# A change to a kernel

A Trainium2 kernel in raw Bass. Each change is traced through the code before it is run; then its result is given, and at the end why.

## The inputs

From the reference program:

~~~python
D_MODEL = 2048
BATCH = 1
SEQ = 512
DEPTH = 1
DEC_BATCH = 8
DEC_SEQ = 1
PAST_LEN = 256
PAGE_SIZE = 128
HEAD_DIM = 64
N_HEADS = 16
D_ATTN = N_HEADS * HEAD_DIM
D_CONV = D_MODEL - D_ATTN
CONV_W = 3
DIL_STEPS = 128
DILATIONS = (1, 4, 16)
WINDOWS = tuple(DIL_STEPS * d for d in DILATIONS)
W_MAX = max(WINDOWS)
N_BUCKETS = 32
MAX_EXACT = N_BUCKETS // 2
MAX_DIST = W_MAX
D_FF = ((8 * D_MODEL + 2) // 3 + 255) // 256 * 256
D_PLE = 256
EPS = 1e-6
SPLITS = [D_ATTN, 2 * D_ATTN, 3 * D_ATTN, 3 * D_ATTN + D_CONV, 3 * D_ATTN + 2 * D_CONV]
D_IN = 3 * D_ATTN + 3 * D_CONV
kernel_name = "hymba_dilated_swa_shortconv_step"
_drawn_inputs = setup_inputs
def setup_inputs(seed: int = 0) -> dict:
    key = jax.random.key(seed)
    ks = jax.random.split(key, 24)
    f32 = jnp.float32
    nrm = lambda k, shape, s=1.0: jax.random.normal(k, shape, f32) * s
    gain = lambda k, shape: 1.0 + 0.05 * jax.random.normal(k, shape, f32)
    L_buf = min(W_MAX, PAST_LEN)
    return {
        "x_prompt": nrm(ks[0], (BATCH, SEQ, D_MODEL)),
        "x_sample": nrm(ks[1], (DEC_BATCH, DEC_SEQ, D_MODEL)),
        "p_prompt": nrm(ks[2], (DEPTH, BATCH, SEQ, D_PLE)),
        "p_sample": nrm(ks[3], (DEPTH, DEC_BATCH, DEC_SEQ, D_PLE)),
        "cache_k": nrm(ks[4], (DEPTH, DEC_BATCH, L_buf, N_HEADS, HEAD_DIM)),
        "cache_v": nrm(ks[5], (DEPTH, DEC_BATCH, L_buf, N_HEADS, HEAD_DIM)),
        "state_conv": nrm(ks[6], (DEPTH, DEC_BATCH, CONV_W - 1, D_CONV)),
        "rel_bias": nrm(ks[7], (N_BUCKETS, N_HEADS), 0.5),
        "g_mix": gain(ks[8], (DEPTH, D_MODEL)),
        "w_in": nrm(ks[9], (DEPTH, D_MODEL, D_IN), D_MODEL ** -0.5),
        "q_norm": gain(ks[10], (DEPTH, HEAD_DIM)),
        "k_norm": gain(ks[11], (DEPTH, HEAD_DIM)),
        "conv_w": nrm(ks[12], (DEPTH, CONV_W, D_CONV), CONV_W ** -0.5),
        "g_attn_out": gain(ks[13], (DEPTH, D_ATTN)),
        "g_conv_out": gain(ks[14], (DEPTH, D_CONV)),
        "w_out": nrm(ks[15], (DEPTH, D_ATTN + D_CONV, D_MODEL), (D_ATTN + D_CONV) ** -0.5),
        "g_ffn": gain(ks[16], (DEPTH, D_MODEL)),
        "w_gate": nrm(ks[17], (DEPTH, D_MODEL, D_FF), D_MODEL ** -0.5),
        "w_up": nrm(ks[18], (DEPTH, D_MODEL, D_FF), D_MODEL ** -0.5),
        "w_down": nrm(ks[19], (DEPTH, D_FF, D_MODEL), D_FF ** -0.5),
        "g_ple": gain(ks[20], (DEPTH, D_MODEL)),
        "w_ple_gate": nrm(ks[21], (DEPTH, D_MODEL, D_MODEL), D_MODEL ** -0.5),
        "w_ple_proj": nrm(ks[22], (DEPTH, D_PLE, D_MODEL), D_PLE ** -0.5),
    }
def setup_inputs(seed=0):
    import zlib
    import numpy as np
    out = dict(_drawn_inputs(seed))
    spreads = {}
    factors = {'g_ple': 21.502}
    for name, (base, spread) in spreads.items():
        noise = np.random.default_rng([zlib.crc32(name.encode()), seed]).standard_normal(out[name].shape)
        drawn = base * np.exp(spread * noise) if base else spread * noise
        out[name] = __import__('jax').numpy.asarray(drawn.astype(out[name].dtype))
    for name, factor in factors.items():
        out[name] = (out[name] * factor).astype(out[name].dtype)
    return out
~~~

## The kernel

This version passes the check below. Parts that the changes do not touch are left out, as marked.

~~~python
from contextlib import ExitStack
import numpy as np
import concourse.bass as bass
from concourse import mybir
F32 = mybir.dt.float32
F32R = mybir.dt.float32r
ALU = mybir.AluOpType
ACT = mybir.ActivationFunctionType
X = mybir.AxisListType.X
P = 128
D_MODEL, SEQ, DEC, PAST = 2048, 512, 8, 256
HEADS, HD = 16, 64
# ... lines 13 to 17 left out
EPS = 1e-6
MASKED = -1e30
T = SEQ + DEC
HALF = T // 2
KT = D_MODEL // P
KA = D_ATTN // P
KC = D_CONV // P
QB = SEQ // P
# ... lines 26 to 35 left out
KCACHE = PAST // P
# ... lines 37 to 45 left out
G_UNITS = 7 * PAIRS
U_D = U_G + G_UNITS
# ... lines 48 to 56 left out
T_GATE = T_PLE + KT
ROWS = dict(mix=0, ffn=KT, ple=2 * KT, attn=3 * KT, conv=3 * KT + KA, taps=3 * KT + KA + KC)
# ... lines 59 to 74 stand in the diff
def bucket_table():
    dist = SEQ - 1 - np.arange(BIAS_W)
# ... lines 77 to 89 left out
class Span:
    def __init__(self, first, per=0, turn=0):
        assert first % HILO == 0 and per % HILO == 0
        self.first, self.per, self.turn = first, per, turn
    def count(self, u):
        return self.turn * self.per + (self.first + u + 1)
    def landed(self, u):
        first = self.first - G_UNITS if self.first >= U_D else self.first
        return self.turn * (16 * self.per // RAW) + 16 * ((first + u) // RAW + 1)
def build(nc, x_prompt, x_sample, p_prompt, p_sample, cache_k, cache_v, state_conv, rel_bias, g_mix,
# ... lines 100 to 111 left out
    def sem(name):
        return ctx.enter_context(nc.semaphore(name))
# ... lines 114 to 118 left out
    cols = sb("cols", [P, N_ROWS])
    ident = sb("ident", [P, P])
    ones = sb("ones", [P, P])
    rstd = sb("rstd", [P, T])
    gsq = sb("gsq", [P, T])
    tmp = sb("tmp", [P, 4, T])
# ... lines 125 to 129 left out
    res, act_t, acc_h = tmp[:, 0:2, :], tmp[:, 2, :], tmp[:, 3, :]
    lower = ExitStack()
    slots_a = sb("slots_a", [P, KT // 2, 2, T], F32R, lower)
    hid = sb("hid", [P, KT, T], scope=lower)
# ... lines 134 to 137 left out
    acc_conv, acc_attn = sums[:, 0, :], sums[:, 1, :]
    rstd_attn = acc_conv
    mix = ExitStack()
# ... lines 141 to 157 left out
    kv = sb("kv", [P, DEC * KCACHE, P], scope=mix)
# ... lines 159 to 165 left out
    p_cols = sb("p_cols", [P, 3, 2 * DEC], scope=mix)
# ... lines 167 to 169 left out
    x_nat = sb("x_nat", [P, QB, D_MODEL], scope=start)
    xs_nat = sb("xs_nat", [DEC, D_MODEL], scope=start)
# ... lines 172 to 191 left out
    last = ExitStack()
# ... lines 193 to 208 left out
    after = ExitStack()
# ... lines 210 to 219 left out
    def mixed(t):
        return (slots_c if t < KT // 2 else slots_a)[:, t % (KT // 2), :, :]
# ... lines 222 to 234 left out
    aux = ctx.enter_context(nc.psum_tensor("aux", [P, 4, 512], F32))
    BANK_S, BANK_D, BANK_T, BANK_O = range(4)
    def halves(tile):
        return tile.rearrange("p (h t) -> p h t", h=2)
    def bank(at):
# ... lines 240 to 248 stand in the diff
    s_unit = sem("unit_multiplied")
    s_read = sem("product_read")
    s_x = sem("operand_tile_split")
    s_xhi = sem("operand_hi_written")
    l_rows, l_xs, l_table, l_state = sem("rows_landed"), sem("xs_landed"), sem("table_landed"), sem("state_landed")
    l_x = [sem(f"x_landed{g}") for g in range(PIECES)]
    l_mix = sem("mix_gain_landed")
    s_const, s_tr0, s_cp0, s_xt = sem("constants"), sem("start_transposed"), sem("start_copied"), sem("xt_copied")
    s_xsq, s_vk = sem("x_squared"), sem("first_vk_scaled")
# ... lines 258 to 260 left out
    s_sq, s_ssq, s_root, s_inv = sem("squared"), sem("heads_summed"), sem("root_ready"), sem("inverse_ready")
# ... lines 262 to 265 left out
    s_ident, s_sqs, s_zero, s_pad = (sem("identity_cleared"), sem("squares_step"), sem("squares_cleared"),
# ... lines 267 to 273 left out
    l_kc, l_vc, l_row = sem("cached_k_landed"), sem("cached_v_landed"), sem("row_bias_landed")
    s_qb, s_mul, s_key, s_str, s_row, s_sexp, s_pc, s_spv, s_out = (
# ... lines 276 to 284 stand in the diff
    l_f = [sem(f"hidden_landed{c}") for c in range(CHUNKS)]
# ... lines 286 to 295 left out
    FIRST = Span(0)
    block = ctx.enter_context(nc.Block())
    @block.sync
    def _(sp):
        def load(at, u, w, k0, nk, col, width=P):
            if not (at.first + u < RAW):
                sp.wait_ge(s_wlo, at.count(u) - RAW)
                sp.sem_inc(s_freed, 1)
# ... lines 304 to 316 stand in the diff
            with sp.Fori(0, 2) as i:
# ... lines 318 to 328 left out
        def block_pair(i, first=False, last=False):
# ... lines 330 to 349 left out
        block_pair(0, first=True)
# ... lines 351 to 394 left out
    def _(pe):
        mm = nc.tensor.matmul
        def unit(at, u, operand, tiles, slot, first, last, ready=None, between=None):
            pe.wait_ge(s_wlo, at.count(u))
            for n, kt in enumerate(tiles):
# ... lines 400 to 409 left out
                for h in range(2):
                    mm(acc[:, slot, h, 0:HALF], w_h, x[:, 1, h * HALF:(h + 1) * HALF], start=False, stop=False)
                for h in range(2):
                    done = mm(acc[:, slot, h, 0:HALF], w_l, x[:, 0, h * HALF:(h + 1) * HALF], start=False, stop=end)
# ... lines 414 to 426 stand in the diff
                if pair_of == 0:
# ... lines 428 to 476 left out
            if g == 7:
                pe.wait_ge(s_row, 5 * a + 5)
                mm(aux[:, BANK_D, KCACHE * 2 * DEC:(KCACHE + 1) * 2 * DEC], ones[0:2 * DEC, :], new_diag[:, :],
                   start=True, stop=True)
                for t in range(KCACHE):
# ... lines 482 to 506 stand in the diff
                pe.wait_ge(s_read, 6 * j + 3)
                nc.tensor.transpose(aux[0:DEC, BANK_O, 0:P], v_t[:, SEQ:T], ident[:, :])
                for b in range(QB):
# ... lines 510 to 515 stand in the diff
                nc.tensor.transpose(aux[0:DEC, BANK_O, P:2 * P], k_t[:, SEQ:T], ident[:, :])
                nc.tensor.transpose(aux[0:DEC + 2, BANK_O, 2 * P:3 * P], u_t[:, SEQ:SEQ + 2 + DEC], ident[:, :])
                for b in range(QB):
                    done = nc.tensor.transpose(aux[:, BANK_T, b * P:(b + 1) * P], k_t[:, b * P:(b + 1) * P], ident[:, :])
                done.then_inc(s_nat, 1)
        def pair(at, j, a):
            for g in range(PAIR_UNITS):
                n = g // 2
                if a is None and g == 1:
                    small_inputs()
                if g % 2 == 0 and (a is not None or n >= 2):
                    pe.wait_ge(s_read, 6 * j + (n - 1))
                if a is None and g == 2:
                    pe.wait_ge(s_cp0, 5)
                unit(at, g, mixed, range(g % 2 * KU, (g % 2 + 1) * KU), n % 2, g % 2 == 0, g % 2 == 1,
                     (s_x, g * KU + 1) if a is None and g < 2 else None,
# ... lines 532 to 539 stand in the diff
        def transpose_x(t):
            if t % XP == 0:
                pe.wait_ge(l_x[t // XP], 16)
            if t >= 4:
                pe.wait_ge(s_xt, t - 3)
# ... lines 545 to 576 left out
        at = Span(U_CONV)
        for i in range(KT):
            pe.wait_ge(s_read, T_CONV + i - 1)
            unit(at, i, mixed, range(KC), i % 2, True, True, (s_x, KT + 1) if i == 0 else None)
            if i == 0:
                pe.wait_ge(s_sqs, SQ_CONV)
                pe.wait_ge(s_root, 2 * KA)
                pe.wait_ge(s_natsb, 5 * KA)
                mm(aux[:, BANK_D, 0:HALF], ones[:, :], acc_conv[:, 0:HALF], start=True, stop=True)
                mm(aux[:, BANK_O, 0:HALF], ones[:, :], acc_conv[:, HALF:T], start=True, stop=True).then_inc(s_nsum, 1)
# ... lines 587 to 593 stand in the diff
        with pe.Fori(0, 4) as i:
# ... lines 595 to 610 left out
        def gate_up(at, it, r, fresh=False):
            first = fresh and r == 0
# ... lines 613 to 618 left out
            for u in range(7):
# ... lines 620 to 634 left out
                begun = first and u in (0, 1, 3)
# ... lines 636 to 642 stand in the diff
        with pe.Fori(1, PAIRS // TURN) as it:
# ... lines 644 to 682 left out
        at = Span(U_PLE)
# ... lines 684 to 726 left out
    def _(act):
        on = nc.scalar.activation
        def split(at, u, width=UNIT):
# ... lines 730 to 733 left out
        def root_of(tile, width):
            return on(halves(tile[:, :]), aux_sum, ACT.Sqrt, bias=EPS, scale=1.0 / width)
        def attention(a, g):
            if 1 <= g <= 8:
                c = g - 1
                w = (c % QB + 1) * P
                act.wait_ge(s_pt, 8 * a + (c + 1))
                if c >= 2:
                    act.wait_ge(s_pv, 4 * a + c // 2)
                on(pthi[:, 0:c % QB + 1, c % 2, :], aux[:, BANK_T, 0:w].rearrange("p (k f) -> p k f", f=P), ACT.Copy
                   ).then_inc(s_pthi, 1)
            if g <= 7:
                w = (g % QB + 1) * P
                act.wait_ge(s_nmax, 8 * a + (g + 1))
                on(prob[:, g % 2, 0:w], prob[:, g % 2, 0:w], ACT.Exp, bias=stats[:, 0:1],
                   accum_out=stats[:, 1:2]).then_inc(s_exp, 1)
            if g == 5:
                act.wait_ge(s_row, 5 * a + 2)
                on(row[:, :], row[:, :], ACT.Exp, bias=row_stats[:, 0:1], accum_out=row_stats[:, 1:2]
                   ).then_inc(s_sexp, 1)
        def q_hi(j, fresh=False):
            act.wait_ge(s_qk, 2 * j + 2)
            if fresh:
                act.wait_ge(d_spill, 64)
            on(q_both[0][0:HD, :], q_t[0:HD, 0:SEQ], ACT.Copy)
            on(q_both[1][HD:P, :], q_t[HD:P, 0:SEQ], ACT.Copy).then_inc(s_qkhi, 1)
        def heads(j, a, g, last):
            if g == 7:
                if a is not None:
# ... lines 763 to 769 stand in the diff
                root_of(qk_rstd, HD).then_inc(s_root, 1)
                act.wait_ge(s_read, 6 * j + 3)
                on(sq[:, :], q_t[:, :], ACT.Square).then_inc(s_sq, 1)
# ... lines 773 to 779 left out
                for e in range(2):
# ... lines 781 to 789 stand in the diff
                    act.wait_ge(d_k, 16 * j)
                    act.wait_ge(d_small, 64 * j)
                on(v_nat[:, :, :], aux[:, BANK_T, :].rearrange("p (b f) -> p b f", b=QB), ACT.Copy).then_inc(s_natsb, 1)
                on(small_nat[0:DEC, 0, :], aux[0:DEC, BANK_O, 0:P], ACT.Copy).then_inc(s_natsb, 1)
                if a is not None:
# ... lines 795 to 802 stand in the diff
                    act.wait_ge(d_k, 16 * j)
                act.wait_ge(d_v, 16 * j + 16)
                act.wait_ge(s_v2, j + 1)
                on(k_nat[:, :, :], aux[:, BANK_T, :].rearrange("p (b f) -> p b f", b=QB), ACT.Copy).then_inc(s_natsb, 1)
                on(small_nat[0:DEC, 1, :], aux[0:DEC, BANK_O, P:2 * P], ACT.Copy).then_inc(s_natsb, 1)
                on(small_nat[0:DEC + 2, 2, :], aux[0:DEC + 2, BANK_O, 2 * P:3 * P], ACT.Copy).then_inc(s_natsb, 1)
        def pair(at, j, a, last=False):
            for g in range(PAIR_UNITS):
# ... lines 811 to 817 stand in the diff
                if last and g == 10:
                    act.wait_ge(s_unit, U_CONV - 1)
                    for c in range(KC - 1):
                        act.wait_ge(s_conv, c + 1)
                        conv_hi(c)
        def conv_hi(c):
            operand_hi(c, hid[:, KA + c, :], ROWS["conv"] + c).then_inc(s_xhi, 1)
        def operand_hi(m, source, gain):
# ... lines 826 to 832 stand in the diff
        act.wait_ge(s_tr0, 1)
# ... lines 834 to 854 stand in the diff
        on(bias_sb.rearrange("h (a w) -> h a w", a=2), acc[0:HEADS, 1, :, 0:BIAS_W // 2], ACT.Copy).then_inc(s_cp0, 1)
        pair(FIRST, 0, None)
# ... lines 857 to 859 left out
        at = Span(U_CONV)
# ... lines 861 to 903 left out
        def parts_hi(p):
# ... lines 905 to 910 left out
            on(hi[:, n, 6, :], parts[p % 2][:, 3, :], ACT.Copy, scale=-1.0).then_inc(s_xphi, 1)
        for i in range(KT):
# ... lines 913 to 916 left out
            if i % 2 == 1 and i // 2 < EARLY + 2:
# ... lines 918 to 923 stand in the diff
            if p + 2 < KP2:
                half_scaled(p + 2)
        def gate_up(at, it, r, fresh=False, last=False):
            i = it * 2 + r // 2
            gate_set = tmp[:, r // 2 * 2:r // 2 * 2 + 2, :]
            first = fresh and r == 0
# ... lines 930 to 988 left out
        for c in range(1, CHUNKS):
# ... lines 990 to 994 left out
            with act.Fori(0, KT // 2) as i:
# ... lines 996 to 998 left out
                for b in range(2):
                    split(at, HILO + 2 + b)
                    if c == CHUNKS - 1:
                        m = i * 2 + b
                        act.wait_ge(s_read, i * 2 + (T_PLE - KT + b + 1))
                        on(slots_b[:, bass.ds(m + 1, 1), 0, :].squeeze(1), hid[:, m, :], ACT.Copy,
                           scale=cols[:, bass.ds(m + ROWS["ple"], 1)]).then_inc(s_xhi, 1)
# ... lines 1006 to 1013 left out
        def gate(i, stored, last_turn=False):
# ... lines 1015 to 1039 left out
    def _(dve):
        V = nc.vector
        def split(at, u, width=UNIT):
# ... lines 1043 to 1045 left out
        def scaled(out, slot, by):
            return V.tensor_tensor(halves(out), acc_of(slot), halves(by[:, :]), ALU.mult)
# ... lines 1048 to 1054 stand in the diff
                dve.wait_ge(s_pthi, 8 * a + (c + 1))
                V.tensor_tensor(ptlo[:, 0:c % QB + 1, c % 2, :], aux[:, BANK_T, 0:w].rearrange("p (k f) -> p k f", f=P),
                                pthi[:, 0:c % QB + 1, c % 2, :].bitcast(F32), ALU.subtract).then_inc(s_pt2, 1)
            if g == 5 or g == 9:
                e = (g - 5) // 4
                dve.wait_ge(s_pv, 4 * a + 2 * (e + 1))
                V.tensor_copy(hid[e * HD:(e + 1) * HD, a, 0:SEQ], aux[e * HD:(e + 1) * HD, BANK_O, :]).then_inc(s_o, 1)
# ... lines 1062 to 1103 left out
            if g == 6:
# ... lines 1105 to 1107 left out
                V.tensor_scalar(row[:, :], row[:, :], row_stats[:, 2:3], None, ALU.mult).then_inc(s_row, 1)
                dve.wait_ge(s_row, 5 * a + 4)
                V.tensor_scalar(new_diag[:, :], ident[0:2 * DEC, 0:2 * DEC], row[:, PAST:PAST + 1], None,
                                ALU.mult).then_inc(s_row, 1)
# ... lines 1112 to 1135 stand in the diff
                rows, others = slice(e * HD, (e + 1) * HD), slice((1 - e) * HD, (2 - e) * HD)
                done = V.tensor_tensor(q_both[e][others, :], q_t[rows, 0:SEQ], q_both[e][rows, :].bitcast(F32),
                                       ALU.subtract)
            done.then_inc(s_qk2, 1)
        def v_lo(j):
            dve.wait_ge(s_vhi, j + 1)
            V.tensor_tensor(vlo[:, :, :], v_nat[:, :, :], vhi[:, :, :].bitcast(F32), ALU.subtract).then_inc(s_v2, 1)
# ... lines 1143 to 1148 stand in the diff
                dve.wait_ge(s_ninv, N_X)
                dve.wait_ge(s_read, 2)
                for tile in (v_t, k_t):
                    V.tensor_tensor(tile[:, :], tile[:, :], rstd[:, :], ALU.mult).then_inc(s_vk, 1)
# ... lines 1153 to 1158 stand in the diff
            if g == 3:
                dve.wait_ge(s_unit, 12 * j + 4)
                if a is None:
                    V.tensor_copy(halves(k_t[:, :]), acc_of(1)).then_inc(s_read, 1)
                else:
                    dve.wait_ge(s_nat, 2 * j)
                    scaled(k_t[:, :], 1, rstd).then_inc(s_read, 1)
            if g == 5:
# ... lines 1167 to 1169 left out
                scaled(q_t[:, :], 0, rstd).then_inc(s_read, 1)
            if g == 7:
# ... lines 1172 to 1174 left out
                scaled(conv[:, :], 1, rstd).then_inc(s_read, 1)
            if g == 9:
                dve.wait_ge(s_unit, 12 * j + 10)
# ... lines 1178 to 1183 stand in the diff
                for e in range(2):
                    rows, others = slice(e * HD, (e + 1) * HD), slice((1 - e) * HD, (2 - e) * HD)
# ... lines 1186 to 1189 left out
            if g == 10:
# ... lines 1191 to 1196 left out
                V.tensor_scalar(conv[:, :], u_t[:, 2:2 + T], tap(2), None, ALU.mult).then_inc(s_tap, 1)
                for n, t in enumerate((1, 0)):
                    dve.wait_ge(s_tap, 5 * j + (2 * n + 1))
                    V.scalar_tensor_tensor(conv[:, 0:SEQ], u_t[:, t:t + SEQ], tap(t), conv[:, 0:SEQ],
                                           ALU.mult, ALU.add).then_inc(s_tap, 1)
# ... lines 1202 to 1209 stand in the diff
                dve.wait_ge(s_read, 6 * j + 6)
                dve.wait_ge(s_tap, 5 * j + 5)
                if a is None:
                    dve.wait_ge(d_spill, 64)
                V.tensor_tensor(hid[:, j + KA, :], conv[:, :], gate_t[:, :], ALU.mult).then_inc(s_conv, 1)
        def norm_head(tile, gain, n):
            dve.wait_ge(s_root, n + 1)
# ... lines 1217 to 1221 left out
        def pair(at, j, a, last=False):
            for g in range(PAIR_UNITS):
                split(at, g + HILO)
                if a is not None:
                    attention(a, g)
                heads(j, a, g, last)
                if last and g == 10:
                    for c in range(KC - 1):
                        conv_lo(c)
        def conv_lo(c):
            dve.wait_ge(s_xhi, KT + c + 1)
            operand_lo(c, hid[:, KA + c, :], ROWS["conv"] + c).then_inc(s_x, 1)
        V.memset(ones[:, :], 1.0).then_inc(s_const, 1)
        V.memset(rel[BUCKETS:BUCKETS + 1, :], 1.0).then_inc(s_const, 1)
        V.memset(acc_conv, 0.0).then_inc(s_const, 1)
        V.memset(acc_attn, 0.0).then_inc(s_const, 1)
        for e in range(2):
            for d in range(2):
                V.memset(headsum[e * HD:(e + 1) * HD, d * HD:(d + 1) * HD], float(e == d)).then_inc(s_const, 1)
                V.memset(half_mask[e * HD:(e + 1) * HD, d:d + 1], float(e == d)).then_inc(s_const, 1)
# ... lines 1242 to 1250 stand in the diff
                split(FIRST, START_SPLITS.index(t))
        dve.wait_ge(s_const, CONSTANTS)
        pair(FIRST, 0, None)
        with dve.Fori(0, KA - 2) as a:
            pair(Span(PAIR_UNITS, PAIR_UNITS, a), a + 1, a)
# ... lines 1256 to 1262 stand in the diff
            if i == 0:
                dve.wait_ge(s_nroot, N_CONV)
                V.reciprocal(rstd[:, :], rstd[:, :]).then_inc(s_ninv, 1)
                dve.wait_ge(s_ninv, N_CONV)
            dve.wait_ge(s_unit, U_CONV + i + 1)
            if i > 0:
                dve.wait_ge(s_h, i)
            scaled(act_t[:, :], i % 2, rstd).then_inc(s_read, 1)
            dve.wait_ge(s_read, T_CONV + i + 1)
# ... lines 1272 to 1278 stand in the diff
                operand_lo(KC + t, hid[:, t, :], ROWS["attn"] + t).then_inc(s_x, 1)
            if i == KT - 1:
                dve.wait_ge(s_nroot, N_ATTN)
# ... lines 1282 to 1336 left out
        def parts_lo(p):
            hi, lo, n = x_parts(p)
            g0 = cols[:, ROWS["ffn"] + 2 * p:ROWS["ffn"] + 2 * p + 1]
            g1 = cols[:, ROWS["ffn"] + 2 * p + 1:ROWS["ffn"] + 2 * p + 2]
            dve.wait_ge(s_xphi, p + 1)
# ... lines 1342 to 1348 stand in the diff
            V.scalar_tensor_tensor(lo[:, n, 1:3, :], halves(hid[:, 2 * p + 1, :]), g1, hi[:, n, 1:3, :].bitcast(F32),
                                   ALU.mult, ALU.subtract)
# ... lines 1351 to 1356 stand in the diff
            dve.wait_ge(s_h, m + KT)
            scaled(act_t[:, :], m % 2, rstd_attn).then_inc(s_read, 1)
            dve.wait_ge(s_read, m + (T_ATTN + 1))
            V.tensor_tensor(hid[:, m, :], act_t[:, :], hid[:, m, :], ALU.add).then_inc(s_h, 1)
# ... lines 1361 to 1364 left out
            if m % 2 == 0 and 0 < m <= 2 * EARLY:
# ... lines 1366 to 1371 stand in the diff
                parts_added(p + 2)
        def hidden_last(i, gate_set):
            dve.wait_ge(s_sc, i * 2 + 2)
            dve.wait_ge(s_f, i * 3 + 1)
            V.tensor_tensor(gate_set, gate_set, up_t[:, :, :], ALU.mult).then_inc(s_f, 1)
# ... lines 1377 to 1379 left out
        def gate_up(at, it, r, fresh=False, last=False):
# ... lines 1381 to 1384 left out
            first = fresh and r == 0
# ... lines 1386 to 1507 left out
    def _(pool):
        G = nc.gpsimd
        def apart():
            pool.sem_inc(s_passed, 1)
        def add_squares(total, tile, before):
            pool.wait_ge(s_sqs, before)
            G.tensor_tensor(gsq[:, :], tile, tile, ALU.mult).then_inc(s_sqs, 1)
            pool.wait_ge(s_sqs, before + 1)
            G.tensor_tensor(total, total, gsq[:, :], ALU.add).then_inc(s_sqs, 1)
# ... lines 1517 to 1528 left out
        def attention(a):
            load_values(a)
            pool.wait_ge(s_row, 5 * a + 1)
            apart()
            load_bias(a + 1)
            pool.wait_ge(s_spv, a + 1)
            apart()
            load_keys(a + 1)
            pool.wait_ge(s_biased, 8 * a + 8)
            apart()
            load_skew(a + 1)
            pool.wait_ge(s_o, 2 * a + 2)
            pool.wait_ge(s_out, 4 * a + 4)
            add_squares(acc_attn, hid[:, a, :], 4 * a + (SQ_X + 2))
# ... lines 1543 to 1562 left out
        G.affine_select(out=ident[:, :], in_=ident[:, :], compare_op=ALU.not_equal, fill=1.0, base=0,
                        pattern=[[-1, P]], channel_multiplier=1).then_inc(s_const, 1)
        def gains(name, count, source):
            first = ROWS[name] - KT
            pool.dma_start(gain_rows[first:first + count, :], source).then_inc(l_rows, 16)
# ... lines 1568 to 1572 left out
        for name, norm in (("q", q_norm), ("k", k_norm)):
            for e in range(2):
                pool.dma_start(gain_rows[ROWS[name] - KT:ROWS[name] - KT + 1, e * HD:(e + 1) * HD], norm
                               ).then_inc(l_rows, 16)
# ... lines 1577 to 1589 stand in the diff
        def store_skew(first, last):
            shifted = bias_dram[first:last, P - 1:P - 1 + SEQ]
            shifted = bass.AP(tensor=shifted.tensor, offset=shifted.offset,
                              ap=[[BIAS_W, last - first], [-1, P], [1, SEQ]])
            pool.dma_start(skew_dram[first:last], shifted).then_inc(d_skew, 16)
        store_skew(0, 2)
        for e in range(2):
            rows = bias_dram[e:HEADS:2, PAST - 1:PAST - 1 + ROW_W]
            pool.dma_start(row_dram[:, :, e, :], rows.unsqueeze(1).broadcast_to([KA, DEC, ROW_W])).then_inc(d_rows, 16)
        load_keys(0)
        pool.wait_ge(d_rows, 32)
# ... lines 1601 to 1609 stand in the diff
            pool.dma_start(xt_dram[:, n * 4:(n + 1) * 4, :], hid[:, n * 4:(n + 1) * 4, :]).then_inc(d_spill, 16)
# ... lines 1611 to 1623 left out
        for i in range(KT):
            if i < 2:
                pool.wait_ge(s_conv, KC)
            else:
                pool.wait_ge(s_h, i - 1)
# ... lines 1629 to 1631 left out
            if i == 12:
# ... lines 1633 to 1640 stand in the diff
        for m in range(KT):
# ... lines 1642 to 1648 stand in the diff
            pool.dma_start(f_dram[:, bass.ds(i * 2, 2), 0, :], sig_t[:, :, :]).then_inc(d_fhi, 16)
            pool.dma_start(f_dram[:, bass.ds(i * 2, 2), 1, :], tmp[:, 2 * s:2 * s + 2, :]
# ... lines 1651 to 1653 left out
        def corner(it, r):
            tile = tmp[:, r // 2 * 2, 0:HALF] if r % 2 == 0 else up_t[:, 0, 0:HALF]
            pool.wait_ge(s_cp, it * 8 + (2 * r + 2))
            G.tensor_tensor(tile, tile, q1_t, ALU.add).then_inc(s_c11, 1)
# ... lines 1658 to 1671 left out
        for m in range(2, KT):
            pool.wait_ge(s_h, 2 * KT + m - 1)
            load_residual(m)
        pool.wait_ge(s_h, 3 * KT)
        pool.wait_ge(d_flo[1], 16 * (PAIRS // 4))
# ... lines 1677 to 1683 stand in the diff
        with pool.Fori(0, KT // 2) as i:
# ... lines 1685 to 1714 left out
~~~

## The check

Each version is built for the chip and then run in the instruction-level simulator with its race detector on. The run must end, and the outputs must be finite and agree with the reference within bounds. A version can fail by a data race, a semaphore race, a deadlock, NaN or inf, wrong values, a read of memory that it has not written, or a refusal by the build. The simulator fills memory that was never written with NaN and refuses most reads of bytes that still belong to an earlier tile.

## Change 1, to the kernel above

~~~diff
--- before.py
+++ after.py
@@ -59,16 +59,16 @@
 ROWS["q"] = ROWS["taps"] + 3 * KC
 ROWS["k"] = ROWS["q"] + 1
 N_ROWS = ROWS["k"] + 1
-SQ_X = KT
+SQ_X = 0
 SQ_CONV = SQ_X + 2 * (KC + KA - 1)
 SQ_ATTN = SQ_X + 2 * (KC + KA)
-SQ_FFN = SQ_ATTN + 2 * KT
+SQ_FFN = SQ_ATTN
 SQ_PLE = SQ_FFN + 2 * KT
 N_X, N_CONV, N_ATTN, N_FFN, N_PLE = range(1, 6)
 CONSTANTS = 13
 PIECES = 8
 XP = KT // PIECES
-START_SPLITS = (2, 5, 9, 12)
+START_SPLITS = (2, 8, 13, 15)
 X_OF = (0, 3, 1, 4, 5, 6, 2)
 Z_, X_, Y_, W_ = (0, 0), (0, 1), (1, 0), (1, 1)
 BANK_OF = (Z_, X_, Z_, Y_, W_, X_, Y_)
@@ -240,9 +240,11 @@
         return acc[:, at[0], at[1], 0:HALF]
     def pair_of(tile):
         return tile.rearrange("p n (h t) -> p n h t", h=2)
+    x_trash = tmp.rearrange("p a t -> p (a t)")[:, 0:D_MODEL]
     def acc_of(slot):
         return acc[:, slot, :, 0:HALF]
-    aux_sum = aux[:, BANK_S:BANK_D + 1, 0:HALF]
+    aux_sum = (aux.rearrange("p b f -> p (b f)")[:, 0:2 * (1024 - HALF)]
+               .rearrange("p (h t) -> p h t", h=2)[:, :, 0:HALF])
     landed = [sem(f"unit_landed{i}") for i in range(RAW)]
     s_whi = sem("weights_hi_written")
     s_wlo = sem("weights_split")
@@ -276,9 +278,11 @@
         sem("q_spread"), sem("keys_times_q"), sem("key_scores"), sem("samples_transposed"),
         sem("row_step"), sem("row_exponentials"), sem("prob_columns"), sem("cached_values_weighted"),
         sem("sample_step"))
+    s_wv = sem("cached_values_times_prob")
     s_nsum, s_nroot, s_ninv = sem("norm_summed"), sem("norm_root"), sem("norm_rstd")
     l_res = [sem(f"residual_landed{i}") for i in range(2)]
     s_h = sem("h_tile_summed")
+    s_hsq, s_hsum = sem("h_tile_squared"), sem("h_squares_added")
     s_sig, s_f, s_fhi = sem("sigmoid"), sem("hidden_step"), sem("hidden_hi")
     d_h = [sem(f"h_stored{g}") for g in range(4)]
     d_fhi, d_flo = sem("hidden_hi_stored"), [sem(f"hidden_lo_stored{i}") for i in range(2)]
@@ -304,13 +308,22 @@
             sp.dma_start(wraw[:, u % RAW, 0:nk * width].rearrange("p (k m) -> p k m", k=nk),
                          w[k0 * P:(k0 + nk) * P, bass.ds(col, width)].rearrange("(k p) m -> p k m", p=P)
                          ).then_inc(landed[u % RAW], 16)
-        def pair(at, j):
+        def load_x(g):
+            at_g = slice(g * XP * P, (g + 1) * XP * P)
+            sp.dma_start(x_nat[:, :, at_g], x_prompt[0, :, at_g].rearrange("(b p) f -> p b f", p=P)
+                         ).then_inc(l_x[g], 16)
+        def pair(at, j, first=False):
             for n, kind in enumerate(KINDS):
                 load(at, 2 * n, w_in, 0, KU, j * P + kind)
+                if first and n == 0:
+                    load_x(4)
+                    load_x(5)
                 load(at, 2 * n + 1, w_in, KU, KU, j * P + kind)
-        sp.dma_start(x_nat[:, :, 0:XP * P], x_prompt[0, :, 0:XP * P].rearrange("(b p) f -> p b f", p=P)
-                     ).then_inc(l_x[0], 16)
-        pair(FIRST, 0)
+                if first and n == 0:
+                    load_x(6)
+                    load_x(7)
+        load_x(0)
+        pair(FIRST, 0, first=True)
         with sp.Fori(0, KA - 1) as a:
             pair(Span(PAIR_UNITS, PAIR_UNITS, a), a + 1)
         for part, m0 in enumerate((KT // 2, 0)):
@@ -414,13 +427,13 @@
             done.then_inc(s_unit, 1)
         def spread_sum(lhs, tile):
             for h in range(2):
-                done = mm(aux[:, BANK_S + h, 0:HALF], lhs[:, :], tile[:, h * HALF:(h + 1) * HALF], start=True, stop=True)
+                done = mm(aux_sum[:, h, :], lhs[:, :], tile[:, h * HALF:(h + 1) * HALF], start=True, stop=True)
             return done
         def products(out, hi, lo, rhi, rlo, begin, end):
             mm(out, hi, rhi, start=begin, stop=False)
             mm(out, hi, rlo, start=False, stop=False)
             return mm(out, lo, rhi, start=False, stop=end)
-        def attention(a, g):
+        def attention(a, g, final=False):
             if g in (3, 5, 7, 9):
                 pair_of = (g - 3) // 2
                 q0 = pair_of % 2 * 2
@@ -482,25 +495,27 @@
                     done = nc.tensor.transpose(aux[:, BANK_D, t * 2 * DEC:(t + 1) * 2 * DEC],
                                                row[:, t * P:(t + 1) * P], ident[0:2 * DEC, 0:2 * DEC])
                 done.then_inc(s_str, 1)
-            if g == 8:
-                pe.wait_ge(s_pc, a + 1)
-                pe.wait_ge(l_vc, 16 * a + 16)
+            if g == 9:
+                if not final:
+                    pe.wait_ge(s_root, 2 * a + 3)
+                pe.wait_ge(s_wv, 3 * a + 3)
                 for b in range(DEC):
-                    for t in range(KCACHE):
-                        done = mm(aux[:, BANK_D, 2 * b:2 * b + 2], kv[:, KCACHE * b + t, :],
-                                  p_cols[:, t, 2 * b:2 * b + 2], start=t == 0, stop=t == KCACHE - 1)
+                    done = mm(aux[:, BANK_D, b:b + 1], kv[:, KCACHE * b, :], ones[:, 0:1], start=True, stop=True)
                 done.then_inc(s_spv, 1)
         def heads(j, a, g):
-            if g == 9:
+            if g == 8:
                 if a is not None:
                     pe.wait_ge(s_biased, 8 * a + 8)
-                    pe.wait_ge(s_out, 4 * a + 4)
+                    pe.wait_ge(s_pc, a + 1)
+                else:
+                    pe.wait_ge(s_nroot, N_X)
                 pe.wait_ge(s_sq, 2 * j + 1)
                 spread_sum(headsum, sq).then_inc(s_ssq, 1)
-            if g == 10:
+            if g == 9:
                 pe.wait_ge(s_root, 2 * j + 1)
                 pe.wait_ge(s_sq, 2 * j + 2)
                 spread_sum(headsum, sq).then_inc(s_ssq, 1)
+            if g == 10:
                 if a is not None:
                     pe.wait_ge(s_pt2, 8 * a + 8)
                     pe.wait_ge(s_o, 2 * a + 2)
@@ -510,6 +525,8 @@
                     done = nc.tensor.transpose(aux[:, BANK_T, b * P:(b + 1) * P], v_t[:, b * P:(b + 1) * P], ident[:, :])
                 done.then_inc(s_nat, 1)
             if g == 11:
+                if a is not None:
+                    pe.wait_ge(s_out, 4 * a + 2)
                 pe.wait_ge(s_natsb, 5 * j + 2)
                 pe.wait_ge(s_qk, 2 * j + 1)
                 pe.wait_ge(s_u, j + 1)
@@ -532,8 +549,12 @@
                      transpose_later if a is None and g == 0 else None)
                 if a is None and g == 4:
                     pe.wait_ge(s_xt, KT)
-                    pe.wait_ge(s_sqs, SQ_X)
-                    spread_sum(ones, acc_attn).then_inc(s_nsum, 1)
+                    pe.wait_ge(s_xsq, QB + 1)
+                    for b in range(QB):
+                        nc.tensor.transpose(aux[:, BANK_S, b * P:(b + 1) * P], gsq[:, b:b + 1].broadcast_to([P, P]),
+                                            ident[:, :])
+                    nc.tensor.transpose(aux[:, BANK_D, 0:DEC], gsq[0:DEC, QB:QB + 1].broadcast_to([DEC, P]),
+                                        ident[0:DEC, 0:DEC]).then_inc(s_nsum, 1)
                 if a is not None:
                     attention(a, g)
                 heads(j, a, g)
@@ -587,7 +608,7 @@
             if i == 1:
                 pe.wait_ge(s_nroot, N_CONV)
             if 1 <= i <= PAIR_UNITS:
-                attention(KA - 1, i - 1)
+                attention(KA - 1, i - 1, final=True)
             if i == 14:
                 pe.wait_ge(s_sqs, SQ_ATTN)
                 spread_sum(ones, acc_attn).then_inc(s_nsum, 1)
@@ -636,7 +657,7 @@
                 done = triples(w, u, range(EARLY if begun else 0, KP2), ready=begun)
                 done.then_inc(s_unit, 1)
                 if first and u == 1:
-                    pe.wait_ge(s_sqs, SQ_FFN)
+                    pe.wait_ge(s_hsum, KT - 1)
                     spread_sum(ones, acc_h).then_inc(s_nsum, 1)
         for r in range(TURN):
             gate_up(Span(U_G), 0, r, fresh=True)
@@ -763,7 +784,7 @@
                     act.wait_ge(s_ssq, 2 * j)
                 act.wait_ge(s_read, 6 * j + 3)
                 on(sq[:, :], k_t[:, :], ACT.Square).then_inc(s_sq, 1)
-            if g == 9:
+            if g == 8:
                 act.wait_ge(s_ssq, 2 * j + 1)
                 if a is not None:
                     act.wait_ge(s_qk, 2 * j)
@@ -781,9 +802,12 @@
                     rows = slice((1 - e) * HD, (2 - e) * HD)
                     done = on(k_hi2[rows, e, :], k_t[e * HD:(e + 1) * HD, 0:SEQ], ACT.Copy)
                 done.then_inc(s_khi2, 1)
-            if g == 10:
+            if g == 9:
                 act.wait_ge(s_ssq, 2 * j + 2)
                 root_of(qk_rstd, HD).then_inc(s_root, 1)
+                if not last:
+                    q_hi(j, a is None)
+            if g == 10:
                 act.wait_ge(s_nat, 2 * j + 1)
                 if a is not None:
                     act.wait_ge(d_v, 16 * j)
@@ -795,8 +819,6 @@
                     act.wait_ge(s_pv, 4 * a + 4)
                 act.wait_ge(s_natsb, 5 * j + 1)
                 on(vhi[:, :, :], v_nat[:, :, :], ACT.Copy).then_inc(s_vhi, 1)
-                if not last:
-                    q_hi(j, a is None)
             if g == 11:
                 act.wait_ge(s_nat, 2 * j + 2)
                 if a is not None:
@@ -811,7 +833,9 @@
                 split(at, g + HILO)
                 if a is None and g == 4:
                     act.wait_ge(s_nsum, N_X)
-                    root_of(rstd, D_MODEL).then_inc(s_nroot, 1)
+                    on(rstd[:, 0:SEQ], aux[:, BANK_S, :], ACT.Sqrt, bias=EPS, scale=1.0 / D_MODEL)
+                    on(rstd[:, SEQ:T], aux[:, BANK_D, 0:DEC], ACT.Sqrt, bias=EPS, scale=1.0 / D_MODEL
+                       ).then_inc(s_nroot, 1)
                 if a is not None:
                     attention(a, g)
                 heads(j, a, g, last)
@@ -826,7 +850,7 @@
             return on(mixed(m)[:, 0, :], source, ACT.Copy, scale=cols[:, gain:gain + 1])
         act.dma_start(mix_rows[:, :], g_mix[0].rearrange("(t p) -> t p", p=P)).then_inc(l_mix, 16)
         act.dma_start(xs_nat[:, :], x_sample[:, 0, :]).then_inc(l_xs, 16)
-        for g in range(1, PIECES):
+        for g in range(1, PIECES // 2):
             at_g = slice(g * XP * P, (g + 1) * XP * P)
             act.dma_start(x_nat[:, :, at_g], x_prompt[0, :, at_g].rearrange("(b p) f -> p b f", p=P)
                           ).then_inc(l_x[g], 16)
@@ -834,21 +858,25 @@
         on(cols[:, 0:KT], acc[:, 1, 1, 0:KT], ACT.Copy).then_inc(s_cp0, 1)
         act.wait_ge(s_tr0, 2)
         on(hid[:, :, SEQ:T], acc[:, 1, 0, 0:KT * DEC].rearrange("p (t b) -> p t b", b=DEC), ACT.Copy).then_inc(s_cp0, 1)
-        def square_x(t):
-            if t >= 4:
-                act.wait_ge(s_sqs, t - 3)
+        def x_hi(t):
             act.wait_ge(s_xt, t + 1)
-            on(tmp[:, t % 4, :], hid[:, t, :], ACT.Square).then_inc(s_xsq, 1)
+            operand_hi(t, hid[:, t, :], ROWS["mix"] + t).then_inc(s_xhi, 1)
         for t in range(KT):
             act.wait_ge(s_tr0, t + 3)
             on(hid[:, t, 0:SEQ], aux[:, t % 4, :], ACT.Copy).then_inc(s_xt, 1)
             if t == 0:
                 act.wait_ge(s_cp0, 2)
             else:
-                square_x(t - 1)
+                x_hi(t - 1)
             if t in START_SPLITS:
                 split(FIRST, START_SPLITS.index(t))
-        square_x(KT - 1)
+        x_hi(KT - 1)
+        for b in range(QB):
+            if b > 0:
+                act.wait_ge(s_xsq, b)
+            on(x_trash, x_nat[:, b, :], ACT.Square, accum_out=gsq[:, b:b + 1]).then_inc(s_xsq, 1)
+        act.wait_ge(s_xsq, QB)
+        on(x_trash[0:DEC, :], xs_nat[:, :], ACT.Square, accum_out=gsq[0:DEC, QB:QB + 1]).then_inc(s_xsq, 1)
         act.wait_ge(s_tr0, KT + 3)
         on(cols[:, KT:N_ROWS], acc[:, 1, 1, 384:384 + N_ROWS - KT], ACT.Copy).then_inc(s_cp0, 1)
         on(state_t[:, :, :], acc[:, 1, 0, 384:512].rearrange("p (t b) -> p t b", t=KC), ACT.Copy).then_inc(s_cp0, 1)
@@ -918,6 +946,10 @@
                 half_scaled(i // 2)
             if i % 2 == 0 and 0 < i <= 2 * EARLY:
                 parts_hi(i // 2 - 1)
+            act.wait_ge(s_h, KT + i + 1)
+            if i > 1:
+                act.wait_ge(s_hsum, i - 1)
+            on(acc_h if i == 0 else gsq[:, :], hid[:, i, :], ACT.Square).then_inc(s_hsq, 1)
         act.wait_ge(s_unit, U_G)
         for p in range(EARLY, KP2):
             parts_hi(p)
@@ -1048,7 +1080,7 @@
         def operand_lo(m, source, gain):
             return V.scalar_tensor_tensor(mixed(m)[:, 1, :], source, cols[:, gain:gain + 1],
                                           mixed(m)[:, 0, :].bitcast(F32), ALU.mult, ALU.subtract)
-        def attention(a, g):
+        def attention(a, g, final=False):
             if 1 <= g <= 8:
                 c = g - 1
                 w = (c % QB + 1) * P
@@ -1112,24 +1144,37 @@
             if g == 7:
                 dve.wait_ge(s_str, 2 * a + 2)
                 V.tensor_copy(p_cols.rearrange("p t c -> p (t c)"), aux[:, BANK_D, 0:3 * 2 * DEC]).then_inc(s_pc, 1)
+                dve.wait_ge(s_pc, a + 1)
+                dve.wait_ge(l_vc, 16 * a + 16)
+                for t in range(KCACHE):
+                    V.tensor_tensor(cached(t), cached(t), p_cols[:, t, :].rearrange("p (b e) -> p b e", b=DEC)
+                                    .unsqueeze(3).broadcast_to([P, DEC, 2, HD]), ALU.mult).then_inc(s_wv, 1)
+                dve.wait_ge(s_wv, 3 * a + 2)
+                V.tensor_tensor(cached(0), cached(0), cached(1), ALU.add).then_inc(s_wv, 1)
             if g == 8:
-                dve.wait_ge(s_pc, a + 1)
                 V.tensor_tensor(out_s[:, :, :], qkv_s[:, 2, :].unsqueeze(2).broadcast_to([P, DEC, 2]),
                                 p_cols[:, KCACHE, :].rearrange("p (b e) -> p b e", b=DEC), ALU.mult).then_inc(s_out, 1)
+            if g == 10:
                 dve.wait_ge(s_out, 4 * a + 1)
                 dve.wait_ge(s_spv, a + 1)
+                if not final:
+                    dve.wait_ge(s_root, 2 * a + 4)
                 V.tensor_tensor(out_s[:, :, :], out_s[:, :, :],
-                                aux[:, BANK_D, 0:2 * DEC].rearrange("p (b e) -> p b e", b=DEC), ALU.add).then_inc(s_out, 1)
+                                aux[:, BANK_D, 0:DEC].unsqueeze(2).broadcast_to([P, DEC, 2]), ALU.add).then_inc(s_out, 1)
                 dve.wait_ge(s_out, 4 * a + 2)
                 for e in range(2):
                     V.tensor_copy(hid[e * HD:(e + 1) * HD, a, SEQ:T], out_s[e * HD:(e + 1) * HD, :, e]).then_inc(s_out, 1)
+        def cached(t):
+            return kv.rearrange("p (b t) (e d) -> p t b e d", t=KCACHE, e=2)[:, t, :, :, :]
         def keys_times_q(e):
             part = kv.rearrange("p (b t) f -> p b t f", t=KCACHE)[:, 4 * e:4 * e + 4, :, :]
             return V.tensor_tensor(part, part, aux[:, BANK_D, :].rearrange("p (b f) -> p b f", b=4)
                                    .unsqueeze(2).broadcast_to([P, 4, KCACHE, P]), ALU.mult)
-        def norm_q(j):
+        def norm_q(j, a):
             norm_head(q_t, ROWS["q"], 2 * j + 1)
             V.tensor_copy(qkv_s[:, 0, :], q_t[:, SEQ:T]).then_inc(s_cols, 1)
+            if a is not None:
+                dve.wait_ge(s_out, 4 * a + 1)
             V.tensor_copy(qkv_s[:, 2, :], v_t[:, SEQ:T]).then_inc(s_cols, 1)
             dve.wait_ge(s_qkhi, 2 * j + 2)
             for e in range(2):
@@ -1143,6 +1188,7 @@
         def heads(j, a, g, last):
             if a is None and g == 5:
                 dve.wait_ge(d_bias, 16)
+                dve.wait_ge(s_xsq, QB + 1)
                 V.memset(u_t[:, 0:2], 0.0).then_inc(s_pad, 1)
                 dve.wait_ge(s_nroot, N_X)
                 V.reciprocal(rstd[:, :], rstd[:, :]).then_inc(s_ninv, 1)
@@ -1153,6 +1199,7 @@
             if g == 1:
                 dve.wait_ge(s_unit, 12 * j + 2)
                 if a is None:
+                    dve.wait_ge(s_xsq, 1)
                     V.tensor_copy(halves(v_t[:, :]), acc_of(0)).then_inc(s_read, 1)
                 else:
                     scaled(v_t[:, :], 0, rstd).then_inc(s_read, 1)
@@ -1178,6 +1225,9 @@
                 scaled(gate_t[:, :], 0, rstd).then_inc(s_read, 1)
                 dve.wait_ge(s_read, 6 * j + 5)
                 V.tensor_tensor(u_t[:, 2:2 + T], conv[:, :], gate_t[:, :], ALU.mult).then_inc(s_u, 1)
+                if not last:
+                    norm_q(j, a)
+            if g == 8:
                 norm_head(k_t, ROWS["k"], 2 * j)
                 V.tensor_copy(qkv_s[:, 1, :], k_t[:, SEQ:T]).then_inc(s_cols, 1)
                 dve.wait_ge(s_qkhi, 2 * j + 1)
@@ -1202,8 +1252,6 @@
                     V.scalar_tensor_tensor(conv[:, SEQ:T], old[:, :, t], tap(t), conv[:, SEQ:T],
                                            ALU.mult, ALU.add).then_inc(s_tap, 1)
                 v_lo(j)
-                if not last:
-                    norm_q(j)
             if g == 11:
                 dve.wait_ge(s_unit, 12 * j + 12)
                 scaled(gate_t[:, :], 1, rstd).then_inc(s_read, 1)
@@ -1242,9 +1290,6 @@
         for t in range(KT):
             if t == 0:
                 dve.wait_ge(s_cp0, 2)
-            dve.wait_ge(s_xt, t + 1)
-            gain = cols[:, ROWS["mix"] + t:ROWS["mix"] + t + 1]
-            V.tensor_scalar(mixed(t)[:, 0, :], hid[:, t, :], gain, None, ALU.mult).then_inc(s_xhi, 1)
             dve.wait_ge(s_xhi, t + 1)
             operand_lo(t, hid[:, t, :], ROWS["mix"] + t).then_inc(s_x, 1)
             if t in START_SPLITS:
@@ -1256,7 +1301,7 @@
         pair(Span((KA - 1) * PAIR_UNITS), KA - 1, KA - 2, last=True)
         at = Span(U_CONV)
         conv_lo(KC - 1)
-        norm_q(KA - 1)
+        norm_q(KA - 1, KA - 2)
         for i in range(KT):
             m = (KA + i) % KT
             split(at, i + HILO)
@@ -1272,7 +1317,7 @@
             dve.wait_ge(l_res[i % 2], 16 * (i // 2 + 1))
             V.tensor_tensor(hid[:, m, :], act_t[:, :], res[:, i % 2, :], ALU.add).then_inc(s_h, 1)
             if 1 <= i <= PAIR_UNITS:
-                attention(KA - 1, i - 1)
+                attention(KA - 1, i - 1, final=True)
             if i < KA - 1 or i == 11:
                 t = min(i, KA - 1)
                 dve.wait_ge(s_xhi, KT + KC + t + 1)
@@ -1342,7 +1387,7 @@
             if p >= EARLY:
                 stored = 7 * HALF * (p - EARLY + 1) - 1
                 dve.wait_ge(d_h[stored // (4 * T)], 16)
-                dve.wait_ge(s_sqs, SQ_ATTN + 2 * (stored // T) + 1)
+                dve.wait_ge(s_hsq, stored // T + 1)
                 dve.wait_ge(s_xp, p)
             V.scalar_tensor_tensor(lo[:, n, 0, :], hid[:, 2 * p, 0:HALF], g0, hi[:, n, 0, :].bitcast(F32),
                                    ALU.mult, ALU.subtract)
@@ -1351,6 +1396,11 @@
             V.tensor_tensor(lo[:, n, 3:6, :], parts[p % 2][:, 0:3, :], hi[:, n, 3:6, :].bitcast(F32), ALU.subtract)
             V.scalar_tensor_tensor(lo[:, n, 6, :], parts[p % 2][:, 3, :], -1.0, hi[:, n, 6, :].bitcast(F32),
                                    ALU.mult, ALU.subtract).then_inc(s_xp, 1)
+        def square_added(m):
+            dve.wait_ge(s_hsq, m + 1)
+            if m > 1:
+                dve.wait_ge(s_hsum, m - 1)
+            V.tensor_tensor(acc_h, acc_h, gsq[:, :], ALU.add).then_inc(s_hsum, 1)
         dve.wait_ge(s_ninv, N_ATTN)
         for m in range(KT):
             dve.wait_ge(s_unit, m + (U_ATTN + 1))
@@ -1366,6 +1416,9 @@
                 parts_lo(m // 2 - 1)
             if m % 2 == 1 and m // 2 < EARLY + 2:
                 parts_added(m // 2)
+            if m > 1:
+                square_added(m - 1)
+        square_added(KT - 1)
         for p in range(EARLY, KP2):
             parts_lo(p)
             if p + 2 < KP2:
@@ -1577,13 +1630,6 @@
         pool.dma_start(state_nat[:, :], state_conv[0].rearrange("b t c -> (b t) c")).then_inc(l_state, 16)
         pool.dma_start(rel[0:BUCKETS, :], rel_bias).then_inc(l_table, 16)
         pool.dma_start(table_sb[:, :], table).then_inc(l_table, 16)
-        for t in range(KT):
-            pool.wait_ge(s_xsq, t + 1)
-            if t > 0:
-                pool.wait_ge(s_sqs, t)
-            else:
-                pool.wait_ge(s_const, CONSTANTS)
-            G.tensor_tensor(acc_attn, acc_attn, tmp[:, t % 4, :], ALU.add).then_inc(s_sqs, 1)
         pool.wait_ge(s_cp0, 5)
         pool.dma_start(bias_dram, bias_sb[:, :]).then_inc(d_bias, 16)
         pool.wait_ge(d_bias, 16)
@@ -1601,9 +1647,8 @@
         load_bias(0)
         pool.wait_ge(d_skew, 16)
         load_skew(0)
+        pool.wait_ge(s_const, CONSTANTS)
         pool.wait_ge(s_nsum, N_X)
-        G.memset(acc_attn, 0.0).then_inc(s_zero, 1)
-        pool.wait_ge(s_zero, 1)
         pool.wait_ge(s_xt, KT)
         for n in range(4):
             pool.wait_ge(s_unit, 4 + n)
@@ -1633,8 +1678,6 @@
                 pool.wait_ge(s_o, 2 * KA)
                 pool.wait_ge(s_out, 4 * KA)
                 add_squares(acc_attn, hid[:, KA - 1, :], SQ_CONV)
-        G.memset(acc_h, 0.0).then_inc(s_zero, 1)
-        pool.wait_ge(s_zero, 2)
         pool.wait_ge(d_v, 16 * KA)
         pool.wait_ge(d_k, 16 * KA)
         pool.wait_ge(d_small, 64 * KA)
@@ -1642,7 +1685,6 @@
             pool.wait_ge(s_h, m + (KT + 1))
             if m % 4 == 3:
                 pool.dma_start(h_dram[:, m - 3:m + 1, :], hid[:, m - 3:m + 1, :]).then_inc(d_h[m // 4], 16)
-            add_squares(acc_h, hid[:, m, :], m * 2 + SQ_ATTN)
         def store_hidden(i, s):
             pool.wait_ge(s_f, i * 3 + 3)
             apart()
@@ -1677,7 +1719,7 @@
         pool.dma_start(p_nat[:, :, :], p_prompt[0, 0].rearrange("(b p) f -> p b f", p=P)).then_inc(l_p, 16)
         pool.dma_start(ps_nat[:, :], p_sample[0, :, 0, :]).then_inc(l_p, 16)
         G.memset(acc_h, 0.0).then_inc(s_zero, 1)
-        pool.wait_ge(s_zero, 3)
+        pool.wait_ge(s_zero, 1)
         with pool.Fori(0, KT) as m:
             pool.wait_ge(s_read, m + (T_PLE - KT + 1))
             add_squares(acc_h, hid[:, m, :], m * 2 + SQ_FFN)
~~~

### Trace

1. Hunks in order.
- Constants: `SQ_X` = 0, `SQ_CONV` = 30, `SQ_ATTN` = `SQ_FFN` = 32; `START_SPLITS` moved.
- New view `x_trash`; `aux_sum` re-laid.
- New semaphores `s_wv`, `s_hsq`, `s_hsum`.
- SP loads x pieces 4 to 7.
- PE: `spread_sum` through `aux_sum`; value sum moves to g 9, `BANK_D` columns 0:8; head sums move to g 8 and 9; new `s_out` wait at g 11; `gsq` transposes; `s_hsum` wait.
- ACT: roots move to g 8 and 9, `q_hi` to g 9; x root; `x_hi`; squares with `accum_out`; h squares.
- DVE: `kv` weighting; `out_s` add moves to g 10; `norm_q` to g 9, k norm to g 8; `s_xsq` waits; `square_added`.
- Pool: x sums, two memsets and one `add_squares` removed.

2. `aux_sum`. HALF = 260, so 2·(1024−260) = 1528 and each half has stride 764. Half 0 is flat 0:260 (`BANK_S`); half 1 is flat 764:1024, which is `BANK_D` columns 252:512. Each output stays inside one bank. The value sums use `BANK_D` columns 0:8, so bytes are disjoint, but the bank is shared with half 1.

3. Start. `l_x[0..3]` come from SP and ACT, `l_x[4..7]` from SP; each gets one DMA of 16. The x loads sit after units 0 and 1, where `at.first + u < RAW` may skip the wait; `RAW` is left out. `x_hi(t)` waits `s_xt` t+1 and gives KT increments of `s_xhi` in order, as DVE's `s_xhi, t + 1` needs. The squares read `x_nat` after ACT saw `s_tr0` up to KT+2, behind PE's `l_x` waits. `x_trash` is 2048 of 4·520 = 2080 columns, and its rewrites are chained on `s_xsq`. `gsq` columns 0:4 and `gsq[0:8, 4]` are all written before PE's `s_xsq, QB + 1`. The transposes fill `BANK_S` 0:512 and `BANK_D` 0:8, which is what the two Sqrt calls read. PE's first head sum waits `s_nroot, N_X`. Whether a zero-step operand is accepted by a transpose, the Trainium skill does not say.

4. Pool counts. `s_sqs`: pair a waits `4 * a + (SQ_X + 2)`; with the x block gone it starts at 0, and 2·(8+8) = 32 = `SQ_ATTN`. `s_zero` has one printed increment left and the wait is 1. The removed `s_const` wait reappears before `s_nsum`. `acc_attn` stays zero from DVE's memset, since nothing adds x squares any more.

5. `BANK_D`, a = 0, j = 1, units 8 and 9. PE g 8 waits `s_biased` 8 and `s_pc` 1 (the DVE copy out of `BANK_D` is complete), then sums: `s_ssq` 3. ACT g 8 reads it: `s_root` 2j+1 = 3. PE g 9 `attention` waits `s_root, 2 * a + 3` = 3 and `s_wv` 3, writes columns 0:8. PE `heads` g 9 waits `s_root` 3, `s_sq` 4, writes `aux_sum`. Does `start=True` harm columns 0:8? The Trainium skill, PSUM — Partial Sum Buffer, states that a first matmul clears the written-bits of the bank, not the data, so the sums stay readable. ACT's q root gives `s_root` 4; DVE g 10 waits `s_root, 2 * a + 4` = 4 before it reads columns 0:8. PE g 11 waits `s_out` 4a+2 = 2, so later bank writes follow that read. For a = 6: `s_root` 15, 16 with j = 7, the last values that exist; `final` drops both waits, correctly.

6. Is the q root's overwrite of `qk_rstd` ordered after DVE's k norm? ACT g 9 prints `s_ssq, 2 * j + 2`; lines 773 to 779 before it are left out, as is the body of `norm_head`. Undecided here. Deadlock: DVE g 9 `norm_q` needs `s_root` 2j+2 from ACT g 9, which needs PE `heads` g 9, which needs `s_sq` from ACT g 8 and `s_wv` from DVE g 7. `q_hi` waits `s_qk` 2j+2 from `norm_head`, before DVE's `s_qkhi` wait. No cycle.

7. `kv`. DVE g 7 waits `s_pc`, `l_vc`, multiplies both key tiles, waits `s_wv` 3a+2, adds. PE sums over keys with `ones[:, 0:1]`: output [128, 1] per sample, with partition e·64+d already weighted by head e. The broadcast add gives the right column after the copy by e. `load_keys(a + 1)` waits `s_spv`, after the last read. `qkv_s[:, 2, :]` is rewritten behind `s_out, 4 * a + 1`, the read at g 8.

8. `q_both`, earlier rewrite. `q_hi` for j now runs at ACT g 9 and writes `q_both[0][0:HD]`, `q_both[1][HD:P]`. Their readers are PE's score matmuls of pair a and, before those, DVE's `norm_q`. PE `heads` g 8 waits `s_biased, 8 * a + 8`, so all eight score blocks are complete, and `q_hi` follows through `s_ssq`, `s_root`, `s_qk`. That chain closes it.

9. h squares, ACT against DVE on `gsq`. ACT i = 0 writes `acc_h`; i = 1 writes `gsq` (`s_hsq` 2); `square_added(1)` waits `s_hsq` 2 and gives `s_hsum` 1; ACT i = 2 waits `s_hsum` 1. Last: i = 15 waits 14, `square_added(15)` gives 15 = KT−1, PE's wait. DVE m increments `s_h` before `square_added(m − 1)`, so ACT never blocks it in a cycle. `parts_lo` waits `s_hsq, stored // T + 1`, the same tile as the old count.

10. Who else uses `gsq` and `acc_h` just before? Pool at i = 12 runs `add_squares(acc_attn, hid[:, KA - 1, :], SQ_CONV)`: writes `gsq` (`s_sqs` 31), reads it (32). ACT i = 1 waits `s_h` KT+2 = 18. PE i = 14 waits `s_sqs, SQ_ATTN` = 32 before `s_nsum`; DVE then waits `s_nroot, N_ATTN` and `s_ninv` before the m loop that gives `s_h` 17 onward. So Pool's `gsq` use is complete. `acc_h` is `tmp[:, 3, :]`, which `qk_rstd` and `row` also use, their last uses complete by `s_h` 17; `res` and `act_t` are slices 0 to 2, and `x_trash` finished at the start.

11. After the sum. PE reads `acc_h` at `first and u == 1`. `gate_set` for r = 2, 3 covers `tmp[:, 2:4]`; those writers are left out. The removed Pool `add_squares` carried `s_sqs` waits and nothing else; Pool's later memset of `acc_h` follows `s_h, 3 * KT`. Pool's PLE squares start at `SQ_FFN` = 32, matching step 4, and their `gsq` write follows `s_read` far later on DVE's chain.

12. Same-engine neighbours. On ACT, the x root's two calls write disjoint columns of `rstd`; the increment sits on the second only, and DVE's reciprocal reads both. The PSUM page calls the ScalarE queue strict FIFO. On DVE g 8, the `out_s` multiply lost `s_pc`, but g 7 already waited for it. `v_t`'s first write waits `s_xsq` 1 only; if `v_t` overlaps `x_nat`, block 0 is what that covers, and `k_t` at g 3 has no such wait. The allocations are left out, so this stays open. No new tiles are allocated.

13. Weighing. No printed line gives a certain fault. The riskiest new access is DVE's read of `aux[:, BANK_D, 0:DEC]` between two users of that bank, closed by `dve.wait_ge(s_root, 2 * a + 4)` and `pe.wait_ge(s_out, 4 * a + 2)`. Open risks, in order: a refusal of the broadcast transposes, an overlap of pair tiles with `x_nat` during the late squares, and the unseen waits at g 9. The forecast is a pass.

Verdict before the run: it passes the check (chance of passing: 57 in 100).

### Result

The version passed the check. It also gave the right result on a Trainium2 chip.

## Why change 1 passed

A near version failed with a data race:

~~~text
PsumBankConflict: PSUM bank conflict (core 0): PE WRITE(aux) and the earlier DVE READ(aux) both use PSUM bank 5, partitions 0-31, and nothing orders them: the earlier instruction is DVE instruction #138 and engine PE is only synchronized with DVE instructions through #137.
Prior Instruction I-8845 : DVE TensorCopy wait:S[samples_transposed]>=R[DVE_tmp_8704] out=[dt.float32@p_cols_set:[[48, 128], [1, 48]]] in=[dt.float32@aux_set+512:[[2048, 128], [1, 48]]]  update:S[prob_columns]++1
[cut]
~~~

From that version to this one:

~~~diff
--- before.py
+++ after.py
@@ -434,5 +434,5 @@
             mm(out, hi, rlo, start=False, stop=False)
             return mm(out, lo, rhi, start=False, stop=end)
-        def attention(a, g):
+        def attention(a, g, final=False):
             if g in (3, 5, 7, 9):
                 pair_of = (g - 3) // 2
@@ -497,4 +497,6 @@
                 done.then_inc(s_str, 1)
             if g == 9:
+                if not final:
+                    pe.wait_ge(s_root, 2 * a + 3)
                 pe.wait_ge(s_wv, 3 * a + 3)
                 for b in range(DEC):
@@ -505,4 +507,5 @@
                 if a is not None:
                     pe.wait_ge(s_biased, 8 * a + 8)
+                    pe.wait_ge(s_pc, a + 1)
                 else:
                     pe.wait_ge(s_nroot, N_X)
@@ -606,5 +609,5 @@
                 pe.wait_ge(s_nroot, N_CONV)
             if 1 <= i <= PAIR_UNITS:
-                attention(KA - 1, i - 1)
+                attention(KA - 1, i - 1, final=True)
             if i == 14:
                 pe.wait_ge(s_sqs, SQ_ATTN)
@@ -1078,5 +1081,5 @@
             return V.scalar_tensor_tensor(mixed(m)[:, 1, :], source, cols[:, gain:gain + 1],
                                           mixed(m)[:, 0, :].bitcast(F32), ALU.mult, ALU.subtract)
-        def attention(a, g):
+        def attention(a, g, final=False):
             if 1 <= g <= 8:
                 c = g - 1
@@ -1155,4 +1158,6 @@
                 dve.wait_ge(s_out, 4 * a + 1)
                 dve.wait_ge(s_spv, a + 1)
+                if not final:
+                    dve.wait_ge(s_root, 2 * a + 4)
                 V.tensor_tensor(out_s[:, :, :], out_s[:, :, :],
                                 aux[:, BANK_D, 0:DEC].unsqueeze(2).broadcast_to([P, DEC, 2]), ALU.add).then_inc(s_out, 1)
@@ -1313,5 +1318,5 @@
             V.tensor_tensor(hid[:, m, :], act_t[:, :], res[:, i % 2, :], ALU.add).then_inc(s_h, 1)
             if 1 <= i <= PAIR_UNITS:
-                attention(KA - 1, i - 1)
+                attention(KA - 1, i - 1, final=True)
             if i < KA - 1 or i == 11:
                 t = min(i, KA - 1)
~~~

The weakest place is `BANK_D`. The new `aux_sum` has a stride of 764 between halves, so half 1 is flat 764:1024, which is `BANK_D` columns 252:512. DVE's copy into `p_cols` reads columns 0:48 of that bank. The bytes are disjoint, but the Trainium skill, PSUM — Partial Sum Buffer, states the deciding rule: two engines on one bank and quadrant collide whatever their addresses, so the guard goes by bank.

The change moved the first `spread_sum(headsum, sq)` to g 8 and dropped the block that held PE's `s_pc` wait. The near version had no replacement. Its message names the DVE TensorCopy from `aux_set+512` into `p_cols_set`, which updates `prob_columns`, against an unordered PE write to bank 5. The PE instruction is cut from the message; it is likely the half 1 matmul of that g 8 sum. `pe.wait_ge(s_pc, a + 1)` in `heads` orders it after the copy. In the kernel before the change, the same wait stood in PE's `attention` at g 8, ahead of the sum at g 9.

The two `s_root` waits guard the same bank: `2 * a + 3` keeps PE's value sums behind ACT's k root, and `2 * a + 4` keeps DVE's read behind ACT's q root and the PE sum before it. No run of a version lacking only these is shown.

The trace in hindsight. The forecast was right. Steps 2 and 5 decided it: half 1 of `aux_sum` shares `BANK_D`, and PE at g 8 waits `s_pc` before summing. Step 13 ranked DVE's read of columns 0:8 as riskiest, while the near version failed on the `p_cols` copy that step 5 had closed.

Steps 3, 6, 11 and 12 rested on left-out lines: `RAW`, the ACT waits before the q root, the `gate_set` writers and the allocations. The result settles the open doubts: the broadcast transposes were built and gave the right result on the chip, and the race detector reported nothing on `x_nat` or `qk_rstd`.

To carry over. When a PSUM view is re-laid or a matmul moves to an earlier unit, list every engine that touches each bank it now reaches, disjoint columns included. Check that the waits of any removed block that guard that bank reappear, or have a replacement that covers them, before the first write to that bank.
